# A change to a kernel

A Trainium2 kernel in Tile. Each change is traced through the code before it is run; then its result is given, and at the end why.

## The inputs

From the reference program:

~~~python
D_MODEL = 1024
BATCH = 1
SEQ = 1024
DEPTH = 2
HEAD_DIM = 64
ROPE_THETA = 10000.0
EPS = 1e-6
N_MIXERS = 2
DIL_GROUPS = ((128, 1), (512, 4), (2048, 16))
N_DIL_GROUPS = len(DIL_GROUPS)
DIL_HEADS = D_MODEL // HEAD_DIM
DIL_WIDTH = DIL_HEADS * HEAD_DIM
DIL_IN = 3 * N_DIL_GROUPS * DIL_WIDTH + DIL_WIDTH
DIFF_HEADS = D_MODEL // HEAD_DIM // 2
DIFF_QK_DIM = HEAD_DIM
DIFF_V_DIM = 2 * HEAD_DIM
DIFF_WIDTH = DIFF_HEADS * DIFF_V_DIM
DIFF_QK_WIDTH = 2 * DIFF_HEADS * DIFF_QK_DIM
DIFF_IN = 2 * DIFF_QK_WIDTH + 2 * DIFF_WIDTH
Q_BLOCK = 128
N_DIL_LAYERS = (DEPTH + 1) // 2
N_DIFF_LAYERS = DEPTH // 2
kernel_name = "hybrid_dilated_diff_attention_trunk"
_drawn_inputs = setup_inputs
def setup_inputs(seed: int = 0) -> dict:
    key = jax.random.key(seed)
    ks = jax.random.split(key, 12)
    f32 = jnp.float32
    x = jax.random.normal(ks[0], (BATCH, SEQ, D_MODEL), f32)
    norm_pre = 1.0 + 0.05 * jax.random.normal(ks[1], (DEPTH, D_MODEL), f32)
    norm_post = 1.0 + 0.05 * jax.random.normal(ks[2], (DEPTH, D_MODEL), f32)
    dil_w_in = jax.random.normal(ks[3], (N_DIL_LAYERS, D_MODEL, DIL_IN), f32) * D_MODEL ** -0.5
    dil_w_out = jax.random.normal(ks[4], (N_DIL_LAYERS, DIL_WIDTH, D_MODEL), f32) * DIL_WIDTH ** -0.5
    diff_w_in = jax.random.normal(ks[5], (N_DIFF_LAYERS, D_MODEL, DIFF_IN), f32) * D_MODEL ** -0.5
    diff_w_out = jax.random.normal(ks[6], (N_DIFF_LAYERS, DIFF_WIDTH, D_MODEL), f32) * DIFF_WIDTH ** -0.5
    diff_lambda_q1 = 0.1 * jax.random.normal(ks[7], (N_DIFF_LAYERS, DIFF_QK_DIM), f32)
    diff_lambda_k1 = 0.1 * jax.random.normal(ks[8], (N_DIFF_LAYERS, DIFF_QK_DIM), f32)
    diff_lambda_q2 = 0.1 * jax.random.normal(ks[9], (N_DIFF_LAYERS, DIFF_QK_DIM), f32)
    diff_lambda_k2 = 0.1 * jax.random.normal(ks[10], (N_DIFF_LAYERS, DIFF_QK_DIM), f32)
    diff_subln = 1.0 + 0.05 * jax.random.normal(ks[11], (N_DIFF_LAYERS, DIFF_V_DIM), f32)
    return {"x": x, "norm_pre": norm_pre, "norm_post": norm_post,
            "dil_w_in": dil_w_in, "dil_w_out": dil_w_out,
            "diff_w_in": diff_w_in, "diff_w_out": diff_w_out,
            "diff_lambda_q1": diff_lambda_q1, "diff_lambda_k1": diff_lambda_k1,
            "diff_lambda_q2": diff_lambda_q2, "diff_lambda_k2": diff_lambda_k2,
            "diff_subln": diff_subln}
def setup_inputs(seed=0):
    import zlib
    import numpy as np
    out = dict(_drawn_inputs(seed))
    spreads = {}
    factors = {'diff_lambda_q2': 23.962,
     'diff_lambda_k2': 46.168,
     'diff_lambda_q1': 8.0,
     'diff_lambda_k1': 8.0}
    for name, (base, spread) in spreads.items():
        noise = np.random.default_rng([zlib.crc32(name.encode()), seed]).standard_normal(out[name].shape)
        drawn = base * np.exp(spread * noise) if base else spread * noise
        out[name] = __import__('jax').numpy.asarray(drawn.astype(out[name].dtype))
    for name, factor in factors.items():
        out[name] = (out[name] * factor).astype(out[name].dtype)
    return out
~~~

## The kernel

This version passes the check below.

~~~python
import math
from contextlib import ExitStack
import numpy as np
import concourse.bass as bass
import concourse.tile as tile
from concourse import mybir
from concourse._compat import with_exitstack
F32 = mybir.dt.float32
F32R = mybir.dt.float32r
AF = mybir.ActivationFunctionType
ALU = mybir.AluOpType
AX = mybir.AxisListType
PSUM = bass.MemoryType.PSUM
DRAM = bass.MemoryType.DRAM
P = 128
T = 1024
D = 1024
KT = D // P
NB = T // P
HD = 64
NG = 3
EPS = 1e-6
NEG = -1.0e30
QSCALE = HD ** -0.5
LAMBDA_INIT = 0.8 - 0.6 * math.exp(-0.3 * 1)
SQ_SHIFT = 2.0 ** -32
SQ_CLAMP = 2.0 ** 40
SQ_LIMIT = 2.0 ** 64
LN_LIMIT = 2.0 ** 62
LEAD0, RATE0 = 1.9, 2.2
LEAD1, RATE1 = 1.9, 1.2
def tables():
    tok = np.arange(T)
    expo = -np.arange(0, HD, 2, dtype=np.float32) / np.float32(HD)
    freqs = np.power(np.float32(10000.0), expo).astype(np.float32)
    ang = (tok.astype(np.float32)[None, :] * freqs[:, None]).astype(np.float32)
    cos, sin = np.cos(ang).astype(np.float32), np.sin(ang).astype(np.float32)
    sc = np.float32(QSCALE)
    cos = np.stack([cos * sc, cos * sc, cos, cos], axis=1).reshape(128, T)
    sin = np.stack([sin * sc, sin * sc, sin, sin], axis=1).reshape(128, T)
    def add(ok):
        return np.where(ok, 0.0, NEG).astype(np.float32)
    p = np.arange(128)
    prev = add(p[None, :] >= p[:, None])
    cur = add(p[None, :] <= p[:, None])
    pair = add((p[None, :] <= p[:, None]) & ((p[None, :] - p[:, None]) % 2 == 0))
    zero = np.zeros((128, 512), np.float32)
    return {
        "cos": np.ascontiguousarray(cos),
        "sin": np.ascontiguousarray(sin),
        "masks": np.ascontiguousarray(np.concatenate([prev, cur, pair], axis=1)),
        "maskd": np.ascontiguousarray(np.concatenate([zero, cur], axis=1)),
        "ident": np.eye(128, dtype=np.float32),
        "ones": np.ones((128, 128), np.float32),
    }
@with_exitstack
def trunk(ctx: ExitStack, tc: tile.TileContext, a: dict, out: bass.AP):
    nc = tc.nc
    ctx.enter_context(tc.manual_schedule(engines={mybir.EngineType.PE}))
    x_v = a["x"][0].rearrange("(n p) c -> n p c", p=P)
    out_v = out[0].rearrange("(n p) c -> n p c", p=P)
    dram = ctx.enter_context(tc.tile_pool(name="dram", bufs=1, space=DRAM))
    v0_d = dram.tile([NG, 16, NB, P, P], F32, name="v0_d")
    v1_d = dram.tile([8, NB, P, 2 * P], F32, name="v1_d")
    st_d = dram.tile([16, NG, 2, T], F32, name="st_d")
    wt_d = dram.tile([16, NG, T], F32, name="wt_d")
    y_d = [dram.tile([KT, P, T], F32, name=f"y_d{l}") for l in range(2)]
    sil_d = [dram.tile([KT, P, T], F32, name=f"sil_d{l}") for l in range(2)]
    qk_d = dram.tile([32, 4, 2, 32, T], F32, name="qk_d")
    h1_d = dram.tile([NB, P, D], F32, name="h1_d")
    keep = ctx.enter_context(tc.tile_pool(name="keep", bufs=1))
    wp = ctx.enter_context(tc.tile_pool(name="wp", bufs=3))
    ps = ctx.enter_context(tc.tile_pool(name="ps", bufs=2, space=PSUM))
    XH = keep.tile([P, KT, T], F32R, name="XH")
    XL = keep.tile([P, KT, T], F32R, name="XL")
    ident = keep.tile([P, P], F32, name="ident")
    nc.sync.dma_start(ident, a["ident"])
    def low(eng, o, full, hi):
        eng.tensor_tensor(o, full, hi.bitcast(F32), ALU.subtract)
    turn = [0]
    def alt():
        turn[0] += 1
        return nc.vector if turn[0] % 2 else nc.gpsimd
    def rstd(pool, ss, scale, tag):
        v = pool.tile([P, 1], F32, tag=tag + "v", name="v")
        r = pool.tile([P, 1], F32, tag=tag + "r", name="r")
        t = pool.tile([P, 1], F32, tag=tag + "t", name="t")
        nc.vector.tensor_scalar(v, ss, scale, EPS, ALU.mult, ALU.add)
        nc.scalar.activation(r, v, AF.Ln)
        nc.scalar.activation(r, r, AF.Exp, scale=-0.5)
        nc.vector.scalar_tensor_tensor(t, r, r, v, ALU.mult, ALU.mult)
        nc.vector.tensor_scalar(t, t, -0.5, 1.5, ALU.mult, ALU.add)
        nc.vector.tensor_mul(r, r, t)
        return r
    def normed(pool, rows, g_b):
        ss = pool.tile([P, 1], F32, tag="ss", name="ss")
        xn = pool.tile([P, D], F32, tag="xn", name="xn")
        nc.scalar.activation(xn, rows, AF.Square, accum_out=ss)
        r = rstd(pool, ss, 1.0 / D, "pre")
        nc.vector.scalar_tensor_tensor(xn, rows, r, g_b, ALU.mult, ALU.mult)
        return xn
    def to_xt(xn, n, tag):
        for c in range(2):
            pt = ps.tile([P, 512], F32, tag=tag, name="pt_x")
            for j in range(4):
                kt = 4 * c + j
                nc.tensor.transpose(
                    out=pt[:, ts(j)], in_=xn[:, ts(kt)], identity=ident
                )
            src = pt.rearrange("p (j q) -> p j q", j=4)
            hi = XH[:, 4 * c : 4 * c + 4, ts(n)]
            nc.scalar.copy(hi, src)
            low(nc.vector, XL[:, 4 * c : 4 * c + 4, ts(n)], src, hi)
    def exp_and_ln():
        tc.keep_in_program_order(nc.scalar.preload_act_table_set("natural_log_exp_and_others"))
    def ts(j, w=P):
        return slice(j * w, (j + 1) * w)
    def bcast_row(pool, src, tag):
        t = pool.tile([P, D], F32, tag=tag, name=tag, bufs=1)
        nc.sync.dma_start(t, src.partition_broadcast(P))
        return t
    def raw_tile(shape):
        return wp.tile(shape, F32, tag="raw", name="raw", bufs=2)
    def w_tiles(shape):
        return (
            wp.tile(shape, F32R, tag="wh", name="wh"),
            wp.tile(shape, F32R, tag="wl", name="wl"),
        )
    def split(wh, wl, raw):
        nc.scalar.copy(wh, raw)
        low(alt(), wl, raw, wh)
    def w_cols(w, c0, nc_):
        return w[:, c0 : c0 + nc_].rearrange("(k p) c -> p k c", p=P)
    def load_cols(w, c0):
        raw = raw_tile([P, KT, P])
        nc.sync.dma_start(raw, w_cols(w, c0, P))
        return raw
    def v_unit(w, c0, xh_, xl_, dst):
        parts = []
        for c in range(2):
            raw = raw_tile([P, 4, 256])
            nc.sync.dma_start(
                raw, w[4 * c * P : 4 * (c + 1) * P, c0 : c0 + 256].rearrange("(k p) c -> p k c", p=P)
            )
            wh, wl = w_tiles([P, 4, 256])
            split(wh, wl, raw)
            parts.append((wh, wl))
        for b2 in range(NB // 2):
            pv = ps.tile([P, 512], F32, tag="pj", name="pv")
            for e in range(2):
                o = pv[:, ts(e, 256)]
                k = 0
                for kt in range(KT):
                    wh, wl = (t[:, kt % 4, :] for t in parts[kt // 4])
                    xh, xl = xh_[:, kt, ts(2 * b2 + e)], xl_[:, kt, ts(2 * b2 + e)]
                    for l, r_ in ((xh, wh), (xh, wl), (xl, wh)):
                        nc.tensor.matmul(o, lhsT=l, rhs=r_, start=k == 0, stop=k == 3 * KT - 1)
                        k += 1
                        yield 256
            dst(b2, pv)
    written = set()
    def qk_unit(pool, unit, w, cq, ck, sub=1, on_pool=False):
        raws = [load_cols(w, cq), load_cols(w, ck)]
        tiles = []
        for half in range(2):
            wh, wl = w_tiles([P, KT, P])
            for s, raw in enumerate(raws):
                src = raw.rearrange("p k (h e f) -> p k h e f", h=2, e=2)[:, :, :, half, :]
                dh = wh.rearrange("p k (f s h) -> p k s h f", s=2, h=2)[:, :, s]
                dl = wl.rearrange("p k (f s h) -> p k s h f", s=2, h=2)[:, :, s]
                split(dh, dl, src)
            tiles.append((wh, wl))
        r = pool.tile([P, 2, T], F32, tag="r", name="r", bufs=1)
        for c in range(2):
            tok = ts(c, 512)
            pp = []
            for half in range(2):
                o = ps.tile([P, 512], F32, tag="pj", name="pqk")
                yield from project(o, *tiles[half], tok)
                pp.append(o)
            nat = (lambda t: t) if sub == 1 else (lambda t: t.rearrange("p (a r) -> p a r", r=sub))
            put = lambda t: t.rearrange("p (r c a) -> p c a r", r=sub, c=2)[:, c]
            if sub == 1:
                put = lambda t: t[:, tok]
            x, eng = pp, nc.vector
            if on_pool:
                x, eng = [pool.tile([P, 512], F32, tag="x", name="x") for _ in range(2)], nc.gpsimd
                for i in range(2):
                    nc.scalar.copy(x[i], pp[i])
            t1, t3, t2, t4 = (pool.tile([P, 512], F32, tag="t", name="t", bufs=3) for i in range(4))
            eng.tensor_mul(t1, x[0], cos[:, tok])
            eng.tensor_mul(t3, x[0], sin[:, tok])
            eng.tensor_mul(t2, x[1], sin[:, tok])
            nc.gpsimd.tensor_sub(put(r[:, 0, :]), nat(t1), nat(t2))
            eng.tensor_mul(t4, x[1], cos[:, tok])
            nc.gpsimd.tensor_add(put(r[:, 1, :]), nat(t4), nat(t3))
        written.add(unit)
        for e in range(2):
            nc.sync.dma_start(qk_d[unit, :, e].rearrange("s f t -> f s t"), r[:, e, :])
    def heads_in(pool, unit, h):
        stack = []
        for s in range(2):
            t = pool.tile([P, T], F32, tag="qs", name="qs")
            src = qk_d[unit, 2 * s + h].rearrange("e f t -> (e f) t")
            for i in range(2):
                nc.sync.dma_start(t[64 * i : 64 * i + 64], src)
            stack.append(t)
        qs, ks = stack
        qh, ql, ka = (pool.tile([P, T], F32R, tag=t, name=t) for t in ("qh", "ql", "ka"))
        nc.scalar.copy(qh, qs)
        nc.scalar.copy(ka, ks)
        low(nc.gpsimd, ql, qs, qh)
        low(nc.vector, ka[64:], ks[64:], ka[64:])
        return qh, ql, ka
    def project(o, wh, wl, tok):
        k = 0
        for kt in range(KT):
            for l, r_ in ((wh, XH), (wh, XL), (wl, XH)):
                nc.tensor.matmul(o, lhsT=l[:, kt, :], rhs=r_[:, kt, tok], start=k == 0, stop=k == 3 * KT - 1)
                k += 1
                yield 512
    def gate_unit(pool, layer, w, c0, f):
        raw = load_cols(w, c0)
        wh, wl = w_tiles([P, KT, P])
        split(wh, wl, raw)
        for c in range(2):
            o = ps.tile([P, 512], F32, tag="pj", name="pg")
            yield from project(o, wh, wl, ts(c, 512))
            s = pool.tile([P, 512], F32, tag="sil", name="sil")
            nc.scalar.activation(s, o, AF.Silu)
            nc.sync.dma_start(sil_d[layer][f, :, ts(c, 512)], s)
    def run(gen):
        for _ in gen:
            pass
    class Filler:
        def __init__(self, gen):
            self.gen, self.credit = gen, 0.0
        def __call__(self, cycles):
            self.credit += cycles
            while self.gen is not None and self.credit > 0:
                try:
                    cost = next(self.gen)
                except StopIteration:
                    self.gen = None
                    return
                if cost is None:
                    self.credit = 0.0
                    return
                self.credit -= cost
        def until(self, unit):
            while unit not in written:
                self.credit -= next(self.gen)
        def rest(self):
            if self.gen is not None:
                run(self.gen)
                self.gen = None
    stored = set()
    def put_y(layer, kt, c, y):
        tok = ts(c, 512)
        if kt == KT - 1:
            nc.scalar.copy(XH[:, kt, tok], y)
            low(nc.vector, XL[:, kt, tok], y, XH[:, kt, tok])
        else:
            nc.sync.dma_start(y_d[layer][kt, :, tok], y)
            if c:
                stored.add((layer, kt))
    def out_block(n, banks, kt, wh, wl):
        for k, (l, r_) in enumerate(((XH, wh), (XH, wl), (XL, wh))):
            for c in range(2):
                nc.tensor.matmul(
                    banks[c], lhsT=l[:, kt, ts(n)], rhs=r_[:, ts(c, 512)],
                    start=kt == 0 and k == 0, stop=kt == KT - 1 and k == 2,
                )
                yield 512
    def out_banks(n):
        return [ps.tile([P, 512], F32, tag=("pj", "s", "pt")[n % 3], name="po") for _ in range(2)]
    def out_weights(pool, w, kt):
        raw = raw_tile([P, D])
        nc.sync.dma_start(raw, w[ts(kt), :])
        if pool is None:
            wh, wl = w_tiles([P, D])
        else:
            wh, wl = (pool.tile([P, D], F32R, tag=f"{t}{kt}", name=t, bufs=1) for t in ("owh", "owl"))
        split(wh, wl, raw)
        return wh, wl
    def out_first(layer, w, banks):
        banks += out_banks(0)
        for kt in range(KT - 1):
            while (layer, kt) not in stored:
                yield None
            yr = raw_tile([P, T])
            nc.sync.dma_start(yr, y_d[layer][kt])
            split(XH[:, kt, :], XL[:, kt, :], yr)
            yield from out_block(0, banks, kt, *out_weights(None, w, kt))
    RESIDENT = 6
    def out_rest(pool, w, banks, finish):
        run(out_block(0, banks, KT - 1, *out_weights(None, w, KT - 1)))
        later, ws = [finish(0, *banks)], {}
        for blocks in ((1, 2), (3, 4), (5, 6), (7,)):
            banks = {n: out_banks(n) for n in blocks}
            for kt in range(KT):
                if kt < RESIDENT and kt not in ws:
                    ws[kt] = out_weights(pool, w, kt)
                wt = ws[kt] if kt in ws else out_weights(None, w, kt)
                for n in blocks:
                    run(out_block(n, banks[n], kt, *wt))
            ready, later = later, []
            for n in blocks:
                later.append(finish(n, *banks[n]))
            if blocks == (7,):
                return ready + later
            for f in ready:
                if f is not None:
                    f()
    def post_norm(pool, p0, p1, g_b, res):
        s2 = pool.tile([P, 2], F32, tag="s2", name="s2")
        ss = pool.tile([P, 1], F32, tag="pss", name="pss")
        t = pool.tile([P, D], F32, tag="pn", name="pn")
        for c, p_ in enumerate((p0, p1)):
            nc.scalar.activation(t[:, ts(c, 512)], p_, AF.Square, accum_out=s2[:, c : c + 1])
        nc.vector.tensor_add(ss, s2[:, 0:1], s2[:, 1:2])
        r = rstd(pool, ss, 1.0 / D, "post")
        for c, p_ in enumerate((p0, p1)):
            nc.vector.scalar_tensor_tensor(
                t[:, ts(c, 512)], p_, r, g_b[:, ts(c, 512)], ALU.mult, ALU.mult
            )
        nc.gpsimd.tensor_add(t, t, res)
        return t
    w0 = a["dil_w_in"][0]
    SUB = (1, 4, 8)
    def by_residue(t, sub):
        return t.rearrange("p (a r) -> p r a", r=sub)
    with tc.tile_pool(name="v0", bufs=3) as vp:
        XBH = vp.tile([P, KT, T], F32R, name="XBH", bufs=1)
        XBL = vp.tile([P, KT, T], F32R, name="XBL", bufs=1)
        def values0(g, quads):
            xh_, xl_ = (XH, XL) if g == 0 else (XBH, XBL)
            for qd in quads:
                def dst(b2, pv, qd=qd):
                    vs = vp.tile([P, 2, 4, 2, HD], F32R, tag="v", name="vs")
                    src = pv.rearrange("p (b h f) -> p (b h) f", b=2, h=4)
                    hi = vs.rearrange("p b h e f -> p (b h) e f")
                    nc.scalar.copy(hi[:, :, 0, :], src)
                    low(nc.vector, hi[:, :, 1, :], src, hi[:, :, 0, :])
                    for e in range(2):
                        nc.sync.dma_start(
                            v0_d[g, 4 * qd : 4 * qd + 4, 2 * b2 + e].rearrange("h k c -> k h c"),
                            vs[:, e].rearrange("p h e f -> p h (e f)").bitcast(F32),
                        )
                yield from v_unit(w0, 2 * NG * D + g * D + qd * 256, xh_, xl_, dst)
        def reorder(sub):
            for kt in range(KT):
                for i, (d_, s_) in enumerate(((XBH, XH), (XBL, XL))):
                    o = d_[:, kt, :].rearrange("p (r a) -> p r a", r=sub)
                    v = by_residue(s_[:, kt, :], sub).bitcast(F32)
                    if i == 0:
                        nc.scalar.copy(o, v)
                    else:
                        alt().tensor_copy(o, v)
        exp_and_ln()
        with tc.tile_pool(name="start", bufs=2) as sp:
            g_b = bcast_row(sp, a["norm_pre"][0], "g_b")
            v = values0(0, (0,))
            for n in range(NB):
                xb = sp.tile([P, D], F32, tag="xb", name="xb")
                nc.sync.dma_start(xb, x_v[n])
                to_xt(normed(sp, xb, g_b), n, "pt")
                if n >= 2 and n % 2 == 0:
                    for _ in range(48):
                        next(v)
            run(v)
        run(values0(0, (1,)))
        reorder(SUB[1])
        for f in range(4):
            run(gate_unit(vp, 0, w0, 3 * NG * D + f * P, f))
        run(values0(1, range(4)))
        reorder(SUB[2])
        for f in range(4, 8):
            run(gate_unit(vp, 0, w0, 3 * NG * D + f * P, f))
        run(values0(0, (2, 3)))
        run(values0(2, range(4)))
    cos = keep.tile([P, T], F32, name="cos")
    sin = keep.tile([P, T], F32, name="sin")
    nc.sync.dma_start(cos, a["cos"])
    nc.sync.dma_start(sin, a["sin"])
    exp_and_ln()
    with tc.tile_pool(name="l0", bufs=2) as lp:
        masks = lp.tile([P, 384], F32, tag="masks", name="masks", bufs=1)
        nc.sync.dma_start(masks, a["masks"])
        mask = [masks[:, 0:256], masks[:, 0:256], masks[:, 256:384]]
        class Head:
            def __init__(self, pr, g, h):
                self.pr, self.g, self.h = pr, g, h
                self.pb, self.pt, self.parts = {}, {}, {}
            def load(self):
                self.fin = heads_in(lp, NG * self.pr + self.g, self.h)
                self.vt = lp.tile([P, NB, P], F32R, tag="v", name="vt")
                nc.sync.dma_start(
                    self.vt.bitcast(F32), v0_d[self.g, 2 * self.pr + self.h].rearrange("b k c -> k b c"))
            def column(self, b):
                return 4 * (b % 2) + b // 2 if self.g == 1 else b
            def keys(self, b):
                alone = self.g == 2 or (b == 0 if self.g == 0 else b % 2 == 0)
                return (b, 1) if alone else (b - 1, 2)
            def scores(self, c):
                qh, ql, ka = self.fin
                st = self.st
                sc = ps.tile([P, 512], F32, tag="s", name="sc")
                pm = lp.tile([P, 512], F32, tag="pm", name="pm", bufs=4)
                nm = lp.tile([P, 2], F32, tag="nm", name="nm")
                cost = 0
                jobs = []
                for b in (2 * c, 2 * c + 1):
                    k0, nk = self.keys(b)
                    w_ = nk * P
                    cols = slice(256 * (b % 2), 256 * (b % 2) + w_)
                    kv = ka[:, k0 * P : k0 * P + w_]
                    for k, q in enumerate((qh, ql)):
                        nc.tensor.matmul(sc[:, cols], lhsT=q[:, ts(b)], rhs=kv, start=k == 0, stop=k == 1)
                        cost += 256
                    for i in range(nk):
                        self.pb[b, k0 + i] = pm[:, cols.start + i * P : cols.start + (i + 1) * P]
                    jobs.append((b % 2, cols, w_, self.column(b)))
                for e, cols, w_, j in jobs:
                    m = mask[self.g]
                    nc.vector.tensor_tensor_reduce(
                        pm[:, cols], sc[:, cols], m[:, m.shape[1] - w_ :], 1.0, -3.0e38,
                        ALU.add, ALU.max, st[:, 0, j : j + 1])
                    nc.vector.tensor_scalar_mul(nm[:, e : e + 1], st[:, 0, j : j + 1], -1.0)
                    nc.scalar.activation(
                        pm[:, cols], pm[:, cols], AF.Exp, bias=nm[:, e : e + 1],
                        accum_out=st[:, 1, j : j + 1])
                return cost
            def transposes(self, c):
                tp = ps.tile([P, 512], F32, tag="pt", name="tp")
                n = 0
                for kb in (2 * c, 2 * c + 1):
                    for b in (kb, kb + 1):
                        if (b, kb) in self.pb:
                            self.pt[kb, b] = n
                            nc.tensor.transpose(out=tp[:, ts(n)], in_=self.pb.pop((b, kb)), identity=ident)
                            n += 1
                w_ = n * P
                ph = lp.tile([P, 512], F32R, tag="ph", name="ph")
                pl = lp.tile([P, 512], F32R, tag="pl", name="pl")
                nc.scalar.copy(ph[:, :w_], tp[:, :w_])
                low(nc.vector, pl[:, :w_], tp[:, :w_], ph[:, :w_])
                self.parts[c] = (ph, pl)
                return 256 * n
            def product(self, c):
                cost = 0
                if c == 0:
                    self.up = [None, None]
                for kb in (2 * c, 2 * c + 1):
                    for half in range(2):
                        qs = [b for b in range(4 * half, 4 * half + 4) if (kb, b) in self.pt]
                        if not qs:
                            continue
                        first = self.up[half] is None
                        if first:
                            self.up[half] = ps.tile([P, 512], F32, tag="u", name="up")
                        at = self.pt[kb, qs[0]]
                        for src in self.parts[c]:
                            nc.tensor.matmul(
                                self.up[half][:, (qs[0] - 4 * half) * P : (qs[-1] + 1 - 4 * half) * P],
                                lhsT=self.vt[:, kb, :], rhs=src[:, at * P : (at + len(qs)) * P],
                                start=first, stop=False, skip_group_check=True)
                            first = False
                            cost += 256
                if c % 2:
                    self.store(c // 2)
                return cost
            def store(self, half):
                up, g = self.up[half], self.g
                ul = lp.tile([HD, 512], F32, tag="ul", name="ul", bufs=1)
                nc.scalar.copy(ul, up[HD:, :])
                uo = self.u[HD * self.h : HD * self.h + HD, :]
                n_ = SUB[g] // 2
                v = uo[:, ts(half, 512)] if g == 0 else by_residue(uo, SUB[g])[:, n_ * half : n_ * (half + 1), :]
                o3 = (lambda t: t) if g == 0 else (lambda t: t.rearrange("p (r a) -> p r a", r=n_))
                nc.vector.tensor_add(v, o3(up[:HD, :]), o3(ul))
        def put_stats(pr, g, st):
            if g == 0:
                tp = ps.tile([P, 512], F32, tag="pt", name="tps")
                nc.tensor.transpose(out=tp[:32, :P], in_=st.rearrange("p h e b -> p (h e b)"), identity=ident)
                sr = lp.tile([32, P], F32, tag="sr", name="sr")
                nc.vector.tensor_copy(sr, tp[:32, :P])
            for h in range(2):
                for e in range(2):
                    row = st_d[2 * pr + h, g, e]
                    if g == 0:
                        nc.sync.dma_start(
                            row.rearrange("(b q) -> b q", b=8), sr[16 * h + 8 * e : 16 * h + 8 * e + 8, :])
                    elif g == 1:
                        nc.sync.dma_start(
                            row.rearrange("(f q r) -> q f r", f=2, r=4),
                            st[:, h, e, :].rearrange("p (f r) -> p f r", f=2))
                    else:
                        nc.sync.dma_start(row.rearrange("(q r) -> q r", r=8), st[:, h, e, :])
        def joint(pr):
            s = lp.tile([P, NG, 2, 16], F32, tag="js", name="js")
            for h in range(2):
                nc.sync.dma_start(
                    s[64 * h : 64 * h + 64],
                    st_d[2 * pr + h].rearrange("g e (p i) -> p g e i", i=16))
            m, den = s[:, :, 0, :], s[:, :, 1, :]
            mx = lp.tile([P, 16], F32, tag="jm", name="jm")
            e = lp.tile([P, NG, 16], F32, tag="je", name="je")
            nc.vector.tensor_max(mx, m[:, 0, :], m[:, 1, :])
            nc.vector.tensor_max(mx, mx, m[:, 2, :])
            for g in range(NG):
                nc.vector.tensor_sub(e[:, g, :], m[:, g, :], mx)
            nc.scalar.activation(e, e, AF.Exp)
            nc.vector.tensor_mul(den, den, e)
            nc.vector.tensor_add(mx, den[:, 0, :], den[:, 1, :])
            nc.vector.tensor_add(mx, mx, den[:, 2, :])
            nc.vector.reciprocal(mx, mx)
            for g in range(NG):
                nc.vector.tensor_mul(e[:, g, :], e[:, g, :], mx)
            for h in range(2):
                nc.sync.dma_start(
                    wt_d[2 * pr + h].rearrange("g (p i) -> p g i", i=16), e[64 * h : 64 * h + 64])
        def combine(pr, us):
            for c in range(2):
                tok = ts(c, 512)
                for g in range(NG):
                    wb = lp.tile([P, 512], F32, tag="wb", name="wb", bufs=3)
                    for h in range(2):
                        nc.sync.dma_start(
                            wb[64 * h : 64 * h + 64], wt_d[2 * pr + h, g, tok].partition_broadcast(64))
                    alt().tensor_mul(us[g][:, tok], us[g][:, tok], wb)
                sil = lp.tile([P, 512], F32, tag="sil", name="sil_in")
                nc.sync.dma_start(sil, sil_d[0][pr, :, tok])
                y = us[0][:, tok]
                nc.gpsimd.tensor_add(y, y, us[1][:, tok])
                nc.gpsimd.tensor_add(y, y, us[2][:, tok])
                nc.vector.tensor_mul(y, y, sil)
                put_y(0, pr, c, y)
        units = [(pr, g) for pr in range(8) for g in range(NG)]
        def filler0():
            for i, (pr, g) in enumerate(units):
                yield from qk_unit(lp, i, w0, g * D + pr * P, NG * D + g * D + pr * P, SUB[g])
            yield from out_first(0, a["dil_w_out"][0], banks)
        heads = [Head(pr, g, h) for pr, g in units for h in range(2)]
        us, stats = {}, {}
        banks = []
        fill = Filler(filler0())
        fill(LEAD0 * 96 * 512)
        fill.credit = 0.0
        fill.until(0)
        heads[0].load()
        nst = 4 * len(heads)
        for i in range(nst + 3):
            if i < nst:
                hd, c = heads[i // 4], i % 4
                if c == 0 and hd.h == 0:
                    stats[hd.pr, hd.g] = lp.tile([P, 2, 2, NB], F32, tag="st", name="st")
                    us[hd.pr, hd.g] = lp.tile([P, T], F32, tag="u", name="u", bufs=3)
                if c == 0:
                    hd.st, hd.u = stats[hd.pr, hd.g][:, hd.h], us[hd.pr, hd.g]
                if c == 1 and i // 4 + 1 < len(heads):
                    nxt = heads[i // 4 + 1]
                    fill.until(NG * nxt.pr + nxt.g)
                    nxt.load()
                fill(RATE0 * hd.scores(c))
            if 0 <= i - 2 < nst:
                hd, c = heads[(i - 2) // 4], (i - 2) % 4
                fill(RATE0 * hd.transposes(c))
                if c == 3 and hd.h == 1:
                    put_stats(hd.pr, hd.g, stats.pop((hd.pr, hd.g)))
                    if hd.g == NG - 1:
                        joint(hd.pr)
            if 0 <= i - 3 < nst:
                hd, c = heads[(i - 3) // 4], (i - 3) % 4
                fill(RATE0 * hd.product(c))
                if c == 3 and hd.h == 1 and hd.g == NG - 1:
                    combine(hd.pr, [us.pop((hd.pr, g)) for g in range(NG)])
        fill.rest()
    with tc.tile_pool(name="o0", bufs=2) as op:
        gp = bcast_row(op, a["norm_post"][0], "gp")
        gn = bcast_row(op, a["norm_pre"][1], "gn")
        def finish0(n, p0, p1):
            xb = op.tile([P, D], F32, tag="xb", name="xb")
            nc.sync.dma_start(xb, x_v[n])
            h = post_norm(op, p0, p1, gp, xb)
            nc.sync.dma_start(h1_d[n], h)
            xn = normed(op, h, gn)
            return lambda: to_xt(xn, n, "u")
        held = out_rest(op, a["dil_w_out"][0], banks, finish0)
        w1 = a["diff_w_in"][0]
        with tc.tile_pool(name="v1", bufs=3) as vp:
            ones_f = vp.tile([P, P], F32, tag="onesf", name="ones_f", bufs=1)
            nc.sync.dma_start(ones_f, a["ones"])
            ones = keep.tile([P, P], F32R, name="ones")
            nc.scalar.copy(ones, ones_f)
            subln = keep.tile([P, 1], F32, name="subln")
            nc.sync.dma_start(subln, a["diff_subln"][0].rearrange("(d o) -> d o", o=1))
            nc.vector.tensor_scalar_mul(subln, subln, (1.0 - LAMBDA_INIT) * SQ_SHIFT)
            lqk = []
            for nm_ in ("q1", "k1", "q2", "k2"):
                t = vp.tile([P, HD], F32, tag="l" + nm_, name="l" + nm_, bufs=1)
                nc.sync.dma_start(t, a["diff_lambda_" + nm_][0].partition_broadcast(P))
                lqk.append(t)
            lsum = vp.tile([P, 2], F32, tag="lsum", name="lsum", bufs=1)
            for i in range(2):
                nc.vector.tensor_tensor_reduce(
                    lqk[2 * i], lqk[2 * i], lqk[2 * i + 1], 1.0, 0.0, ALU.mult, ALU.add, lsum[:, i : i + 1])
            nc.scalar.activation(lsum, lsum, AF.Exp)
            lam = keep.tile([P, 1], F32, name="lam")
            nc.vector.tensor_sub(lam, lsum[:, 0:1], lsum[:, 1:2])
            nc.vector.tensor_scalar_add(lam, lam, LAMBDA_INIT)
            for v2 in range(4):
                def dst(b2, pv, v2=v2):
                    vs = vp.tile([P, 2, 2, 2, P], F32R, tag="v", name="vs")
                    src = pv.rearrange("p (b h f) -> p (b h) f", b=2, h=2)
                    hi = vs.rearrange("p b h e f -> p (b h) e f")
                    nc.scalar.copy(hi[:, :, 0, :], src)
                    low(nc.vector, hi[:, :, 1, :], src, hi[:, :, 0, :])
                    for e in range(2):
                        nc.sync.dma_start(
                            v1_d[2 * v2 : 2 * v2 + 2, 2 * b2 + e].rearrange("h k c -> k h c"),
                            vs[:, e].rearrange("p h e f -> p h (e f)").bitcast(F32),
                        )
                v = v_unit(w1, 2 * D + v2 * 256, XH, XL, dst)
                if v2 == 0:
                    for n, f in zip((96, 0, 48), held):
                        for _ in range(n):
                            next(v)
                        f()
                run(v)
            for f in range(8):
                run(gate_unit(vp, 1, w1, 3 * D + f * P, f))
    exp_and_ln()
    with tc.tile_pool(name="l1", bufs=2) as lp:
        md = lp.tile([P, 640], F32, tag="md", name="md", bufs=1)
        nc.sync.dma_start(md, a["maskd"])
        class DiffHead:
            def __init__(self, h):
                self.h = h
                self.pm, self.stat, self.pt, self.bank = {}, {}, {}, [None, None]
            def load(self, part):
                fill.until(24 + self.h)
                if part == 0:
                    self.fin = []
                    self.vt = []
                    for j in range(2):
                        vt = lp.tile([P, 4, 2, P], F32R, tag="v", name="vt", bufs=3)
                        nc.sync.dma_start(
                            vt.bitcast(F32),
                            v1_d[self.h, 4 * j : 4 * j + 4].rearrange("b k (e c) -> k b e c", e=2))
                        self.vt.append(vt)
                self.fin.append(heads_in(lp, 24 + self.h, part))
            def scores(self, i, s):
                wq = (i + 1) * P
                qh, ql, ka = self.fin[s]
                pm = lp.tile([P, T], F32, tag=f"pm{s}", name=f"pm{s}", bufs=4 - 3 * s)
                mx = lp.tile([P, 4], F32, tag=f"mx{s}", name=f"mx{s}")
                nch = (wq + 511) // 512
                cost = 0
                for j in range(nch):
                    w_ = min(512, wq - 512 * j)
                    sc = ps.tile([P, 512], F32, tag="s", name="sc")
                    kv = ka[:, 512 * j : 512 * j + w_]
                    for k, q in enumerate((qh, ql)):
                        nc.tensor.matmul(sc[:, :w_], lhsT=q[:, ts(i)], rhs=kv, start=k == 0, stop=k == 1)
                        cost += max(w_, 256)
                    m_ = md[:, 640 - w_ :] if j == nch - 1 else md[:, :512]
                    nc.vector.tensor_tensor_reduce(
                        pm[:, 512 * j : 512 * j + w_], sc[:, :w_], m_, 1.0, -3.0e38,
                        ALU.add, ALU.max, mx[:, j : j + 1])
                if nch == 2:
                    nc.vector.tensor_max(mx[:, 0:1], mx[:, 0:1], mx[:, 1:2])
                nc.vector.tensor_scalar_mul(mx[:, 2:3], mx[:, 0:1], -1.0)
                nc.scalar.activation(
                    pm[:, :wq], pm[:, :wq], AF.Exp, bias=mx[:, 2:3], accum_out=mx[:, 3:4])
                nc.vector.reciprocal(mx[:, 3:4], mx[:, 3:4])
                if s == 0:
                    self.pm[i], self.stat[i] = pm, mx
                else:
                    p0, m0 = self.pm[i], self.stat.pop(i)
                    nc.vector.tensor_mul(mx[:, 3:4], mx[:, 3:4], lam)
                    nc.vector.tensor_scalar_mul(pm[:, :wq], pm[:, :wq], mx[:, 3:4])
                    nc.vector.scalar_tensor_tensor(
                        p0[:, :wq], p0[:, :wq], m0[:, 3:4], pm[:, :wq], ALU.mult, ALU.subtract)
                return cost
            def transposes(self, c, k2):
                tp = ps.tile([P, 512], F32, tag="pt", name="tp")
                ph = lp.tile([P, 512], F32R, tag="ph", name="ph")
                pl = lp.tile([P, 512], F32R, tag="pl", name="pl")
                spans, used = [], 0
                for kb in (2 * k2, 2 * k2 + 1):
                    qs = [i for i in (2 * c, 2 * c + 1) if i >= kb]
                    for e, i in enumerate(qs):
                        nc.tensor.transpose(
                            out=tp[:, ts(used + e)], in_=self.pm[i][:, ts(kb)], identity=ident)
                    spans.append((kb, used, len(qs)))
                    used += len(qs)
                w_ = used * P
                nc.scalar.copy(ph[:, :w_], tp[:, :w_])
                low(nc.vector, pl[:, :w_], tp[:, :w_], ph[:, :w_])
                self.pt[c, k2] = (ph, pl, spans)
                return 256 * used
            def product(self, c, k2):
                half = c // 2
                if c % 2 == 0 and k2 == 0:
                    self.bank[half] = ps.tile([P, 512], F32, tag="u", name="ob")
                oc = self.bank[half][:, ts(c % 2, 256)]
                ph, pl, spans = self.pt.pop((c, k2))
                cost = 0
                for kb, at, n in spans:
                    cols = slice(at * P, (at + n) * P)
                    for k, (e, src) in enumerate(((0, ph), (1, ph), (0, pl))):
                        nc.tensor.matmul(
                            oc[:, 256 - n * P :], lhsT=self.vt[kb // 4][:, kb % 4, e, :], rhs=src[:, cols],
                            start=kb == 0 and k == 0, stop=kb == 2 * c + 1 and k == 2,
                            skip_group_check=True)
                        cost += 256
                if c % 2 and k2 == c:
                    self.squares(half)
                return cost
            def squares(self, half):
                os_ = lp.tile([P, 512], F32, tag="os", name="os_", bufs=1)
                sq = lp.tile([P, 512], F32, tag="sq", name="sq", bufs=1)
                sqh = lp.tile([P, 512], F32R, tag="yh", name="sqh", bufs=1)
                sql = lp.tile([P, 512], F32R, tag="yl", name="sql", bufs=1)
                nc.scalar.copy(os_, self.bank[half])
                nc.vector.tensor_scalar(sq, os_, SQ_SHIFT, SQ_CLAMP, ALU.mult, ALU.min)
                nc.vector.tensor_scalar_max(sq, sq, -SQ_CLAMP)
                nc.scalar.square(sq, sq)
                nc.scalar.copy(sqh, sq)
                low(nc.vector, sql, sq, sqh)
                self.sq = (os_, sq, sqh, sql)
            def norm(self, half):
                os_, sq, sqh, sql = self.sq
                sm = ps.tile([P, 512], F32, tag="pt", name="sm")
                nc.tensor.matmul(sm, lhsT=ones, rhs=sqh, start=True, stop=False)
                nc.tensor.matmul(sm, lhsT=ones, rhs=sql, start=False, stop=True)
                v = lp.tile([P, 512], F32, tag="x", name="nv")
                z = lp.tile([P, 512], F32, tag="x", name="nz")
                nc.vector.tensor_scalar(v, sm, 1.0 / P, EPS * SQ_SHIFT * SQ_SHIFT, ALU.mult, ALU.add)
                nc.vector.tensor_scalar(z, sm, SQ_LIMIT, None, ALU.is_lt)
                nc.vector.tensor_scalar_min(v, v, LN_LIMIT)
                nc.scalar.activation(sq, v, AF.Ln)
                nc.scalar.activation(sq, sq, AF.Exp, scale=-0.5)
                nc.gpsimd.tensor_mul(z, z, sq)
                nc.gpsimd.tensor_mul(v, v, sq)
                nc.gpsimd.tensor_mul(v, v, sq)
                nc.vector.tensor_scalar(v, v, -0.5, 1.5, ALU.mult, ALU.add)
                nc.gpsimd.tensor_mul(v, v, z)
                nc.vector.scalar_tensor_tensor(os_, os_, subln, v, ALU.mult, ALU.mult)
                sil = lp.tile([P, 512], F32, tag="sil", name="sil_in", bufs=1)
                nc.sync.dma_start(sil, sil_d[1][self.h, :, ts(half, 512)])
                nc.gpsimd.tensor_mul(os_, os_, sil)
                put_y(1, self.h, half, os_)
                return 1024
        def filler1():
            for h in range(8):
                yield from qk_unit(lp, 24 + h, w1, h * P, D + h * P, on_pool=True)
            yield from out_first(1, a["diff_w_out"][0], banks)
        heads = [DiffHead(h) for h in range(8)]
        banks = []
        fill = Filler(filler1())
        fill(LEAD1 * 96 * 512)
        fill.credit = 0.0
        fill.until(24)
        heads[0].load(0)
        heads[0].load(1)
        pairs = [(hd, c) for hd in heads for c in range(4)]
        norms = []
        for i in range(len(pairs) + 3):
            first, second = [], []
            if i < len(pairs):
                hd, c = pairs[i]
                for b in (2 * c, 2 * c + 1):
                    for s in range(2):
                        first.append(lambda hd=hd, b=b, s=s: hd.scores(b, s))
                if c >= 2 and hd.h < 7:
                    nxt = heads[hd.h + 1]
                    first.insert(2, lambda nxt=nxt, c=c: nxt.load(c - 2) or 0)
            if 0 <= i - 1 < len(pairs):
                hd, c = pairs[i - 1]
                for k2 in range(c + 2):
                    if k2 <= c:
                        second.append(lambda hd=hd, c=c, k2=k2: hd.transposes(c, k2))
                    if k2 >= 1:
                        second.append(lambda hd=hd, c=c, k2=k2: hd.product(c, k2 - 1))
                if c % 2:
                    norms.append((i + 1 + (c == 3), lambda hd=hd, c=c: hd.norm(c // 2)))
            if norms and norms[0][0] == i:
                second.append(norms.pop(0)[1])
            jobs = sorted(
                [((j + 0.5) / len(l) * (0.55, 1.0)[k], k, f)
                 for k, l in enumerate((first, second)) for j, f in enumerate(l)],
                key=lambda v: v[:2])
            for _, _, job in jobs:
                fill(RATE1 * job())
        fill.rest()
    with tc.tile_pool(name="o1", bufs=2) as op:
        gp = bcast_row(op, a["norm_post"][1], "gp")
        def finish1(n, p0, p1):
            hb = op.tile([P, D], F32, tag="hb", name="hb")
            nc.sync.dma_start(hb, h1_d[n])
            o = post_norm(op, p0, p1, gp, hb)
            nc.sync.dma_start(out_v[n], o)
        out_rest(op, a["diff_w_out"][0], banks, finish1)
_INS = ["x", "norm_pre", "norm_post", "dil_w_in", "dil_w_out", "diff_w_in", "diff_w_out",
        "diff_lambda_q1", "diff_lambda_k1", "diff_lambda_q2", "diff_lambda_k2", "diff_subln"]
_OUT = (1, T, D)
def kernel(**inputs):
    import concourse.bacc as bacc
    from concourse.bass_utils import run_bass_kernel_spmd
    nc = bacc.Bacc("TRN2", target_bir_lowering=False, num_devices=1)
    arrays, aps = {}, {}
    host = {n: np.ascontiguousarray(inputs[n]) for n in _INS}
    host.update(tables())
    for name, arr in host.items():
        arrays[f"in_{name}_dram"] = arr
        aps[name] = nc.dram_tensor(
            f"in_{name}_dram", arr.shape, mybir.dt.from_np(arr.dtype), kind="ExternalInput").ap()
    out = nc.dram_tensor("out_0_dram", _OUT, F32, kind="ExternalOutput").ap()
    with tile.TileContext(nc) as tc:
        trunk(tc, aps, out)
    r = run_bass_kernel_spmd(nc, [arrays], core_ids=[0])
    return r.results[0]["out_0_dram"]
TCARGS=dict(schedule_with_timeline_sim=True)
~~~

## The check

Each version is built for the chip and then run in the instruction-level simulator with its race detector on. The run must end, and the outputs must be finite and agree with the reference within bounds. A version can fail by a data race, a semaphore race, a deadlock, NaN or inf, wrong values, a read of memory that it has not written, or a refusal by the build. The simulator fills memory that was never written with NaN and refuses most reads of bytes that still belong to an earlier tile. Tile gives a tile its slot at its first write; tiles of one tag take their slots in the order in which the code first writes them, while other ready work may be reordered; a deadlock over slots is found when the kernel is built.

## Change 1, to the kernel above

~~~diff
--- before.py
+++ after.py
@@ -27,8 +27,8 @@
 SQ_CLAMP = 2.0 ** 40
 SQ_LIMIT = 2.0 ** 64
 LN_LIMIT = 2.0 ** 62
-LEAD0, RATE0 = 1.9, 2.2
-LEAD1, RATE1 = 1.9, 1.2
+LEAD0, RATE0, LATE0 = 1.9, 2.2, 2
+LEAD1, RATE1, LATE1 = 2.2, 1.05, 2
 def tables():
     tok = np.arange(T)
     expo = -np.arange(0, HD, 2, dtype=np.float32) / np.float32(HD)
@@ -187,7 +187,9 @@
                 x, eng = [pool.tile([P, 512], F32, tag="x", name="x") for _ in range(2)], nc.gpsimd
                 for i in range(2):
                     nc.scalar.copy(x[i], pp[i])
-            t1, t3, t2, t4 = (pool.tile([P, 512], F32, tag="t", name="t", bufs=3) for i in range(4))
+            t1, t2, t3, t4 = (
+                pool.tile([P, 512], F32, tag="t", name="t", bufs=3 - on_pool) if i < 2 or not on_pool
+                else x[i - 2] for i in range(4))
             eng.tensor_mul(t1, x[0], cos[:, tok])
             eng.tensor_mul(t3, x[0], sin[:, tok])
             eng.tensor_mul(t2, x[1], sin[:, tok])
@@ -219,15 +221,22 @@
                 nc.tensor.matmul(o, lhsT=l[:, kt, :], rhs=r_[:, kt, tok], start=k == 0, stop=k == 3 * KT - 1)
                 k += 1
                 yield 512
-    def gate_unit(pool, layer, w, c0, f):
+    def gate_unit(pool, layer, w, c0, f, among_exp=False):
         raw = load_cols(w, c0)
         wh, wl = w_tiles([P, KT, P])
         split(wh, wl, raw)
         for c in range(2):
             o = ps.tile([P, 512], F32, tag="pj", name="pg")
             yield from project(o, wh, wl, ts(c, 512))
-            s = pool.tile([P, 512], F32, tag="sil", name="sil")
-            nc.scalar.activation(s, o, AF.Silu)
+            s = pool.tile([P, 512], F32, tag="sil", name="sil", bufs=1 if among_exp else 3)
+            if among_exp:
+                nc.scalar.activation(s, o, AF.Exp, scale=-1.0)
+                nc.vector.tensor_scalar_add(s, s, 1.0)
+                for j in range(2):
+                    nc.vector.reciprocal(s[:, ts(j, 256)], s[:, ts(j, 256)])
+                nc.vector.tensor_mul(s, s, o)
+            else:
+                nc.scalar.activation(s, o, AF.Silu)
             nc.sync.dma_start(sil_d[layer][f, :, ts(c, 512)], s)
     def run(gen):
         for _ in gen:
@@ -375,7 +384,7 @@
             run(gate_unit(vp, 0, w0, 3 * NG * D + f * P, f))
         run(values0(1, range(4)))
         reorder(SUB[2])
-        for f in range(4, 8):
+        for f in range(4, 8 - LATE0):
             run(gate_unit(vp, 0, w0, 3 * NG * D + f * P, f))
         run(values0(0, (2, 3)))
         run(values0(2, range(4)))
@@ -529,7 +538,7 @@
                         nc.sync.dma_start(
                             wb[64 * h : 64 * h + 64], wt_d[2 * pr + h, g, tok].partition_broadcast(64))
                     alt().tensor_mul(us[g][:, tok], us[g][:, tok], wb)
-                sil = lp.tile([P, 512], F32, tag="sil", name="sil_in")
+                sil = lp.tile([P, 512], F32, tag="sil_in", name="sil_in", bufs=1)
                 nc.sync.dma_start(sil, sil_d[0][pr, :, tok])
                 y = us[0][:, tok]
                 nc.gpsimd.tensor_add(y, y, us[1][:, tok])
@@ -540,6 +549,9 @@
         def filler0():
             for i, (pr, g) in enumerate(units):
                 yield from qk_unit(lp, i, w0, g * D + pr * P, NG * D + g * D + pr * P, SUB[g])
+                if pr == 7 and g < LATE0:
+                    f = 8 - LATE0 + g
+                    yield from gate_unit(lp, 0, w0, 3 * NG * D + f * P, f, True)
             yield from out_first(0, a["dil_w_out"][0], banks)
         heads = [Head(pr, g, h) for pr, g in units for h in range(2)]
         us, stats = {}, {}
@@ -628,7 +640,7 @@
                             next(v)
                         f()
                 run(v)
-            for f in range(8):
+            for f in range(8 - LATE1):
                 run(gate_unit(vp, 1, w1, 3 * D + f * P, f))
     exp_and_ln()
     with tc.tile_pool(name="l1", bufs=2) as lp:
@@ -735,8 +747,8 @@
                 sm = ps.tile([P, 512], F32, tag="pt", name="sm")
                 nc.tensor.matmul(sm, lhsT=ones, rhs=sqh, start=True, stop=False)
                 nc.tensor.matmul(sm, lhsT=ones, rhs=sql, start=False, stop=True)
-                v = lp.tile([P, 512], F32, tag="x", name="nv")
-                z = lp.tile([P, 512], F32, tag="x", name="nz")
+                v = lp.tile([P, 512], F32, tag="yh", name="nv", bufs=1)
+                z = lp.tile([P, 512], F32, tag="yl", name="nz", bufs=1)
                 nc.vector.tensor_scalar(v, sm, 1.0 / P, EPS * SQ_SHIFT * SQ_SHIFT, ALU.mult, ALU.add)
                 nc.vector.tensor_scalar(z, sm, SQ_LIMIT, None, ALU.is_lt)
                 nc.vector.tensor_scalar_min(v, v, LN_LIMIT)
@@ -748,7 +760,7 @@
                 nc.vector.tensor_scalar(v, v, -0.5, 1.5, ALU.mult, ALU.add)
                 nc.gpsimd.tensor_mul(v, v, z)
                 nc.vector.scalar_tensor_tensor(os_, os_, subln, v, ALU.mult, ALU.mult)
-                sil = lp.tile([P, 512], F32, tag="sil", name="sil_in", bufs=1)
+                sil = lp.tile([P, 512], F32, tag="sil_in", name="sil_in", bufs=1)
                 nc.sync.dma_start(sil, sil_d[1][self.h, :, ts(half, 512)])
                 nc.gpsimd.tensor_mul(os_, os_, sil)
                 put_y(1, self.h, half, os_)
@@ -756,6 +768,8 @@
         def filler1():
             for h in range(8):
                 yield from qk_unit(lp, 24 + h, w1, h * P, D + h * P, on_pool=True)
+                if h >= 8 - LATE1:
+                    yield from gate_unit(lp, 1, w1, 3 * D + h * P, h, True)
             yield from out_first(1, a["diff_w_out"][0], banks)
         heads = [DiffHead(h) for h in range(8)]
         banks = []
~~~

### Trace

1. Hunks in order.
- a. LEAD1 1.9→2.2, RATE1 1.2→1.05; new LATE0 = LATE1 = 2.
- b. qk_unit: tag "t" gets `bufs=3 - on_pool`; with on_pool, t3 and t4 become x[0] and x[1] (tag "x"); name order becomes t1, t2, t3, t4.
- c. gate_unit: flag among_exp; tag "sil" bufs 1 or 3; silu built from Exp, add, reciprocal, multiply by PSUM tile o (tag "pj").
- d. The second loop of layer 0 early gates shrinks to f = 4, 5.
- e. combine: tag "sil_in", bufs=1.
- f. filler0: gates 6, 7 after units 21, 22; they write sil_d[0] and read XH/XL.
- g. Layer 1 early gates shrink to f = 0..5.
- h. norm: v and z move from tag "x" to "yh" and "yl", bufs=1.
- i. norm: sil moves to tag "sil_in".
- j. filler1: gates 6, 7 after units 30, 31.

2. Hunk b without on_pool (layer 0). The generator gives four "t" tiles with `bufs=3 - False` = 3. They are first written as t1, t3, t2, t4. t4 needs a freed slot; `tensor_sub(put(r[:, 0, :]), nat(t1), nat(t2))` stands before the write of t4 and frees t1 and t2. No cycle, and the values are those of the old code, since all four tiles are alike.

3. Hunk b with on_pool (layer 1, `filler1` passes `on_pool=True`). Now t1, t2 are "t" tiles in 2 slots, t3 is x[0], t4 is x[1]. The unchanged lines run as follows.
- `eng.tensor_mul(t1, x[0], cos[:, tok])`: t1 = x0·cos.
- `eng.tensor_mul(t3, x[0], sin[:, tok])`: x[0] becomes x0·sin in place. Is x[0] needed raw afterwards? The remaining multiplies read x[1] only, so no.
- `eng.tensor_mul(t2, x[1], sin[:, tok])`: t2 = x1·sin, read before x[1] changes.
- `tensor_sub`: r0 = x0·cos − x1·sin.
- `eng.tensor_mul(t4, x[1], cos[:, tok])`: x[1] becomes x1·cos.
- `tensor_add(put(r[:, 1, :]), nat(t4), nat(t3))`: r1 = x1·cos + x0·sin.
Both results equal the old formulas. The in-place operands overlap exactly, all in SBUF, legal for GpSimd. Tile tracks the read-then-write on x[0] and x[1]. For c = 1, new x and t tiles wait for the c = 0 readers, all earlier in the code.

4. Hunk c, values. s = exp(−o), s + 1, 1/s, times o gives o·sigmoid(o) = silu(o). o is a normed row times weights of scale D^-0.5, of order 1, so exp(−o) stays far below overflow. Exp is in natural_log_exp_and_others, the set that `exp_and_ln()` loads before each attention pool; the Trainium skill, "ScalarE: Activation LUTs", lists exp and ln in that set. `nc.vector.tensor_mul(s, s, o)` has one PSUM input; the Trainium skill, "PSUM — Partial Sum Buffer", allows at most one. The ScalarE read and the VectorE read of o's bank are ordered through s. The halves `ts(j, 256)` cover columns 0..511. Bufs: pool vp calls use 3, which equals the pool default; lp calls use 1, and after hunks e and i no other "sil" tile exists in either lp.

5. "pj" slots with the gate in the filler. Two slots. Gate c = 0 and c = 1 each take one, after the previous unit's pp readers, which are earlier in the code. The next unit's pp[0] waits on `tensor_mul(s, s, o)` of c = 0, also earlier. `out_first` takes "pj" banks only after all gates are traced. The single "sil" slot is freed by the store DMA, which waits on nothing later.

6. Hunk f: is sil_d[0][6] written before combine(6) reads it? heads index = 6·pr + 2g + h. Head 41 is (6, 2, 1); combine(6) fires at i − 3 = 167, i = 170. Gate 6 follows unit 21 = (7, 0). `fill.until(22)` runs at c == 1 with nxt = head 44, so i = 173, which is too late to force it. The credit must be counted.
- Costs: a unit is 96·512 = 49152; a gate is 48·512 = 24576.
- Needed by i = 170: 22 units + 1 gate = 1,105,920, plus one step to resume past the last yield.
- Per head: scores 4·1024 = 4096. Transposes: g0 15, g1 12, g2 8 blocks, times 256 = 3840, 3072, 2048.
- Products, two matmuls per (kb, half): g0 has 9 groups (kb = 3 spans both halves) = 4608; g1 and g2 have 8 = 4096.
- Heads: 12544, 11264, 10240. Per pair: 68,096 × 2.2 = 149,811.
- Lead: 1.9·49152 = 93,389, rounded up to 93,696, then credit is reset.
- Through pair 6: 93,696 + 7·149,811 = 1,142,374, plus three score steps of head 42 (6,758), about 1,149,000.
`until` subtracts from credit, so it never lowers the total, and no `None` is yielded before out_first. 1,149,000 exceeds 1,105,920 by about 43,000; gate 6 is fully traced first. Gate 7 precedes unit 23, forced by `fill.until(23)` at i = 181, well before combine(7) at i = 194.

7. Do the gates read XH after it is overwritten? `put_y` writes XH[:, 7] only for kt = 7, in combine(7) and in head 7's norm; out_first follows the gates inside the generator. Layer 0 is closed by step 6. Layer 1 follows below.

8. Hunk j, layer 1. Gate 6 follows unit 30 and precedes unit 31. `nxt.load` for head 7 calls `fill.until(31)` at i = 26 (head 6, c = 2), inserted at position 2 of 5, key 0.275. norm(6, 0) is queued at i = 26 for i = 27. Gate 6 is written in time.
Gate 7 follows unit 31 and no `until` forces it. norm(7, 0) is queued at i = 30 and runs at i = 31, last in `second`. It reads sil_d[1][7] and overwrites XH[:, 7, 0:512].
- Needed: 8·49152 + 2·24576 = 442,368, plus a resume.
- Scores per (i, s): 512, 512, 768, 1024, 1536, 1536, 1792, 2048 = 9728; both s: 19,456.
- Transposes: 4c + 3 blocks per c, 36 in all = 9216.
- Products: 10 calls × 6 × 256 = 15,360. Norms: 2048.
- Per head 46,080 × 1.05 = 48,384.
- Lead: 2.2·49152 = 108,134, rounded to 108,544.
- Heads 0..6: 338,688, running total 447,232; norm(6, 1) runs at i = 30 and is included.
- Head 7 by then adds all scores (keys below 0.55), transposes of c = 0..2 (5376) and products of c = 0..2 (9216): 34,048 × 1.05 = 35,750.
The total near 482,900 is 40,000 over the need. Gate 7's matmuls and both stores are traced before norm(7, 0), so it reads the unmodified XH and the DRAM rows are written. A lead of 2.2 units only advances the generator into unit 26, whose qk_d rows are its own.

9. Hunk h: slot cycle on "yh"/"yl"? sqh and sql hold the single slots until the two `sm` matmuls have read them. v and z are first written from sm, after those matmuls, so the slots are free. The next `squares` needs v and z released, which requires norm to precede it in the code.
- squares(h, 0) at i = 4h + 2; norm(h, 0) at 4h + 3.
- squares(h, 1) at 4h + 4; norm(h, 1) at 4h + 6.
- squares(h+1, 0) also falls at 4h + 6. That step's `second` is T(1,0), T(1,1), P(1,0), P(1,1), norm, so squares(h+1, 0) comes before norm(h, 1) by this count.
This would overwrite `os_` with bufs=1 in the passing code too, so the count is rechecked. At i = 4h + 4, i − 1 = 4h + 3 has c = 3, and `i + 1 + (c == 3)` = 4h + 6. At i = 4h + 6, pairs[4h + 5] is head h+1, c = 1, so the count stands.

10. Consequence at i = 6 for h = 0, in the order of the code. squares(1, 0) writes `nc.scalar.copy(os_, self.bank[half])` into a new "os" tile. The one slot belongs to head 0's os_, whose readers lie in norm(0, 1), traced next. Only TensorE is under `manual_schedule`; other ready work may be reordered, so in the passing code norm's work can run first: its matmuls need only the old sqh/sql, and v, z came from tag "x". Now the "yh" tiles are first written in code order: sqh(0,1), sqh(1,0), v(0,1). sqh(1,0) needs the new sq, which needs the new os_, which needs the old os_ released. That release follows `scalar_tensor_tensor(os_, os_, subln, v, ...)`, which needs v(0,1). v(0,1) may be written only after sqh(1,0), and with one slot after its release in norm(1, 0). The cycle is closed; "yl" has the same one through z.

11. Space: "t" in l1 loses a slot, l0's sil total stays at two tiles, l1 gains one; growth is nil.

12. Weighing. The rotary aliasing, the Exp-built gate and the late gates all close. The cycle of step 10 on tag "yh" holds on every schedule, from the first head boundary of layer 1, and a slot deadlock is found at build. The forecast is a deadlock reported before any run.

Verdict before the run: it deadlocks (chance of passing: 10 in 100).

### Result

The version deadlocked.

~~~text
DeadlockException: Deadlock detected!
Tile vt_16855 (needed by I-16856, InstDMACopy from kernel.py::660) is waiting for a slot of tag 'v' of pool 'l1' (bufs=3); all of that tag's slots are held by vt_16287, vt_16289, vt_16853.
Tile sil_in_17148 (needed by I-17149, InstDMACopy from kernel.py::764) is waiting for a slot of tag 'sil_in' (without tag= or offset=, a tile's tag is its name) of pool 'l1' (bufs=1); all of that tag's slots are held by sil_in_16974.
Tile os__16945 (needed by I-16949, InstTensorCopy from kernel.py::738) is waiting for a slot of tag 'os' of pool 'l1' (bufs=1); all of that tag's slots are held by os__16721.
Tile wh_17811 (needed by I-17813, InstTensorCopy from kernel.py::130) is waiting for a slot of tag 'wh' (without tag= or offset=, a tile's tag is its name) of pool 'wp' (bufs=3); all of that tag's slots are held by wh_16621, wh_17216, wh_17222.
Tile raw_18396 (needed by I-18397, InstDMACopy from kernel.py::136) is waiting for a slot of tag 'raw' (without tag= or offset=, a tile's tag is its name) of pool 'wp' (bufs=2); all of that tag's slots are held by raw_17807, raw_17809.
If the tiles on a line above must be live at the same time, raise bufs= for their tag or give some of them another tag.
  line 835, in kernel: with tile.TileContext(nc) as tc:
~~~

## Trying a fix

Step 10 found it: `os__16945`, the tile of squares(1, 0), waits for `os__16721`, whose last reads in norm(0, 1) need `nv` and `nz` queued behind sqh and sql. `sil_in_16974` is held there too. The two tiles of `norm` need slots outside the queues of `squares`.

~~~diff
--- before.py
+++ after.py
@@ -748,6 +748,6 @@
                 nc.tensor.matmul(sm, lhsT=ones, rhs=sqh, start=True, stop=False)
                 nc.tensor.matmul(sm, lhsT=ones, rhs=sql, start=False, stop=True)
-                v = lp.tile([P, 512], F32, tag="yh", name="nv", bufs=1)
-                z = lp.tile([P, 512], F32, tag="yl", name="nz", bufs=1)
+                v = lp.tile([P, 512], F32, tag="x", name="nv")
+                z = lp.tile([P, 512], F32, tag="x", name="nz")
                 nc.vector.tensor_scalar(v, sm, 1.0 / P, EPS * SQ_SHIFT * SQ_SHIFT, ALU.mult, ALU.add)
                 nc.vector.tensor_scalar(z, sm, SQ_LIMIT, None, ALU.is_lt)
~~~

`qk_unit` and `norm` each take two "x" tiles and trace every reader of them before the next group, and no "x" tile's inputs wait on a later group, so two slots close no cycle here. Only those two lines return; the late gates and the aliased rotary tiles stay. Pool `l1` already had two "x" slots, so space does not grow. The longer life of x[0] and x[1] still ends inside its own group. The risk left is a fault in the late gates that the deadlock hid. Chance of passing: 91 in 100.

The patched version passed the check.

The run confirms that the deadlock is gone and that the late gates, the rotary aliasing and the smaller "t" ring pass together; the patched version was not run on a chip. The patch cures the fault and adds no order between `squares` and `norm`. It gives up the move of `v` and `z` off tag "x", so `norm` shares those slots with `qk_unit` again. Tags of their own would break the cycle too, but they would add two tiles of 2 KiB per partition. By the printed shapes, `keep`, `wp` and `l1` already take over 207.5 KiB of the roughly 208 KiB that the Trainium skill, "SBUF — State Buffer", gives as usable, so by this count they would not fit as the pools stand.

## Why change 1 failed

The rule is Tile's: tiles of one tag are first written in code order, each taking its slot at that write. The late `norms.append((i + 1 + (c == 3), ...))` also stood in the passing kernel. There `v` and `z` came from tag "x", which `squares` never writes, so norm(h, 1) could finish and release `os_` although squares(h+1, 0) stands before it in the code.

On a chip. The build stops while the instructions are being ordered, so no program exists and nothing reaches a chip.

The trace in hindsight. Steps 9 and 10 decided it, and step 9's job order is the one that the loop over k2 = 0, 1, 2 gives. Two remarks of step 9 are false. That the slots are free for `v` and `z` holds for norm(h, 0) and norm(7, 1) only: at a head boundary sqh and sql of head h+1 stand ahead of them. And squares(h+1, 0) would not overwrite `os_`: its write waits for the slot, as step 10 says. Step 11 holds as well: l0 goes from two "sil" slots to one "sil" plus one "sil_in", and l1 loses a "t" slot and gains one tile. One count is short: step 6 leaves out the four transposes of head 42 traced at i = 170 (1024 × 2.2 = 2,253), so the total is about 1,151,400 and the margin about 45,500; its conclusion stands. The patched version keeps the rotary aliasing, the Exp-built gate and the late gates, so the conclusions of steps 3 to 8 agree with its passing run.

To carry over. When a tile is moved onto a tag that another stage also writes, work out the traced order of the two stages at every loop boundary, here the head boundary. Check that no tile of that tag is first written ahead of one that its own inputs wait on.
